# A change to a kernel

A Trainium2 kernel in raw Bass. Each change is traced through the code before it is run; then its result is given, and at the end why.

## The inputs

From the reference program:

~~~python
D_MODEL = 1024
BATCH = 1
SEQ = 1024
DEPTH = 1
DEC_BATCH = 8
DEC_SEQ = 8
PAST_LEN = 1024
PAGE_SIZE = 128
HG_HEADS = 4
HG_DK = 128
HG_DV = 128
HG_KW = HG_HEADS * HG_DK
HG_WIDTH = HG_HEADS * HG_DV
HG_CHUNK = 32
FOX_HEADS = 8
FOX_DH = 64
FOX_WIDTH = FOX_HEADS * FOX_DH
Q_BLOCK = 128
D_FF = 4 * D_MODEL
N_BRANCH = 2
N_MOD = 6
RMS_EPS = 1e-6
SPLIT_SIZES = (HG_KW, HG_KW, HG_WIDTH, HG_WIDTH, FOX_WIDTH, FOX_WIDTH, FOX_WIDTH, FOX_HEADS, N_BRANCH * D_MODEL)
IN_COLS = sum(SPLIT_SIZES)
SPLIT_IDX = [int(i) for i in np.cumsum(SPLIT_SIZES)[:-1]]
kernel_name = "hybrid_hgrn2_fox_adaln_step"
_drawn_inputs = setup_inputs
def setup_inputs(seed: int = 0) -> dict:
    key = jax.random.key(seed)
    ks = jax.random.split(key, 32)
    f32 = jnp.float32
    def nrm(k, shape, scale):
        return jax.random.normal(k, shape, f32) * scale
    n_pages = PAST_LEN // PAGE_SIZE
    n_used = DEC_BATCH * n_pages
    n_phys = n_used + max(1, n_used // 4)
    page_table = jax.random.permutation(ks[0], n_phys)[:n_used].reshape(DEC_BATCH, n_pages).astype(jnp.int32)
    return {
        'x_prompt': nrm(ks[1], (BATCH, SEQ, D_MODEL), 1.0),
        'x_sample': nrm(ks[2], (DEC_BATCH, DEC_SEQ, D_MODEL), 1.0),
        'c_prompt': nrm(ks[3], (BATCH, D_MODEL), 1.0),
        'c_sample': nrm(ks[4], (DEC_BATCH, D_MODEL), 1.0),
        'cache_k': nrm(ks[5], (DEPTH, n_phys, PAGE_SIZE, FOX_HEADS, FOX_DH), 1.0),
        'cache_v': nrm(ks[6], (DEPTH, n_phys, PAGE_SIZE, FOX_HEADS, FOX_DH), 1.0),
        'cache_logf': jax.nn.log_sigmoid(2.0 + nrm(ks[7], (DEPTH, n_phys, PAGE_SIZE, FOX_HEADS), 1.0)),
        'state_hgrn': nrm(ks[8], (DEPTH, DEC_BATCH, HG_HEADS, HG_DK, HG_DV), 0.5),
        'page_table': page_table,
        'ada_w': nrm(ks[9], (DEPTH, D_MODEL, N_MOD * D_MODEL), 0.5 * D_MODEL ** -0.5),
        'ada_b': nrm(ks[10], (DEPTH, N_MOD * D_MODEL), 0.02),
        'norm_mix_pre': 1.0 + nrm(ks[11], (DEPTH, D_MODEL), 0.02),
        'norm_mix_post': 1.0 + nrm(ks[12], (DEPTH, D_MODEL), 0.02),
        'norm_mlp_pre': 1.0 + nrm(ks[13], (DEPTH, D_MODEL), 0.02),
        'norm_mlp_post': 1.0 + nrm(ks[14], (DEPTH, D_MODEL), 0.02),
        'w_in': nrm(ks[15], (DEPTH, D_MODEL, IN_COLS), D_MODEL ** -0.5),
        'hgrn_lower_bounds': nrm(ks[16], (DEPTH + 1, HG_KW), 0.1),
        'hgrn_onorm': 1.0 + nrm(ks[17], (DEPTH, HG_DV), 0.02),
        'fox_b_f': 2.0 + nrm(ks[18], (DEPTH, FOX_HEADS), 0.1),
        'w_br_h': nrm(ks[19], (DEPTH, HG_WIDTH, D_MODEL), HG_WIDTH ** -0.5),
        'w_br_f': nrm(ks[20], (DEPTH, FOX_WIDTH, D_MODEL), FOX_WIDTH ** -0.5),
        'w_out': nrm(ks[21], (DEPTH, D_MODEL, D_MODEL), D_MODEL ** -0.5),
        'w_mlp_up': nrm(ks[22], (DEPTH, D_MODEL, D_FF), D_MODEL ** -0.5),
        'w_mlp_down': nrm(ks[23], (DEPTH, D_FF, D_MODEL), D_FF ** -0.5),
    }
def setup_inputs(seed=0):
    import zlib
    import numpy as np
    out = dict(_drawn_inputs(seed))
    spreads = {}
    factors = {'norm_mix_pre': 2.936,
     'norm_mix_post': 62.491,
     'norm_mlp_pre': 80.337,
     'norm_mlp_post': 113.319,
     'hgrn_onorm': 23.368,
     'cache_v': 2.953,
     'cache_logf': 64.0,
     'cache_k': 3.017}
    for name, (base, spread) in spreads.items():
        noise = np.random.default_rng([zlib.crc32(name.encode()), seed]).standard_normal(out[name].shape)
        drawn = base * np.exp(spread * noise) if base else spread * noise
        out[name] = __import__('jax').numpy.asarray(drawn.astype(out[name].dtype))
    for name, factor in factors.items():
        out[name] = (out[name] * factor).astype(out[name].dtype)
    return out
~~~

## The kernel

This version passes the check below. Parts that the changes do not touch are left out, as marked.

~~~python
from contextlib import ExitStack
import concourse.bass as bass
from concourse import mybir
F32 = mybir.dt.float32
F32R = mybir.dt.float32r
BF16 = mybir.dt.bfloat16
I32 = mybir.dt.int32
ALU = mybir.AluOpType
ACT = mybir.ActivationFunctionType
AX = mybir.AxisListType.X
P = 128
NEG = -1e30
EPS = 1e-6
HG_CHUNK = 32
def build_layer(nc, x_prompt, x_sample, c_prompt, c_sample, cache_k, cache_v, cache_logf, state_hgrn, page_table,
# ... lines 16 to 19 left out
    _, L, D = x_prompt.shape
    NB, LS, _ = x_sample.shape
    TS = NB * LS
    T = L + TS
    KD = D // P
    NT = L // P
    _, NPHYS, PAGE, FH, DH = cache_k.shape
    NPG = page_table.shape[1]
    PAST = NPG * PAGE
    HH, DK, DV = state_hgrn.shape[2:]
    HW, FW = HH * DK, FH * DH
# ... lines 31 to 33 left out
    G = FW // P
# ... lines 35 to 39 left out
    UT = MB // P
# ... lines 41 to 49 left out
    U_FF, U_FOX, U_HG = 0, 1, 1 + 3 * G
    U_MG = U_HG + 4 * HH
    U_OUT = U_MG + 2 * KD
    U_MLP = U_OUT + KD
# ... lines 54 to 73 left out
    with ExitStack() as ctx:
# ... lines 75 to 78 left out
        with nc.sbuf_tensor("x1_home", [P, KD * T], F32) as x1_home:
            pass
        h_hi = sb("h_hi", [P, KD, T], F32R)
        with nc.sbuf_tensor("x_cols", [P, KD, T], F32) as x_cols:
            pass
        h_lo = sb("h_lo", [P, KD, T], F32R)
# ... lines 85 to 118 left out
        with nc.sbuf_tensor("mix", [P, G + HH, T], F32) as mix:
# ... lines 120 to 122 left out
        with nc.sbuf_tensor("work_r", [P, WORK], F32R) as work_r:
# ... lines 124 to 139 left out
        psum = ctx.enter_context(nc.psum_tensor("psum", [P, 8 * 512], F32))
        def bank(i, a=0, b=512, rows=P):
# ... lines 142 to 144 left out
        def acc(slot):
            return psum[:, 1536 * slot + 512 - SIDE:1536 * slot + 512 - SIDE + T]
        raw_landed = [sem("raw_landed0"), sem("raw_landed1")]
        w_hi_ready, w_lo_ready = sem("w_hi_ready"), sem("w_lo_ready")
        unit_done, acc_read = sem("unit_done"), sem("acc_read")
        done_of = {e: sem(f"phase_done_{e}") for e in ("pe", "act", "dve", "pool")}
# ... lines 151 to 160 left out
        x_scaled, h_tr, h_raw, h_split = map(
            sem, ("x_scaled", "h_tr", "h_raw", "h_split"))
# ... lines 163 to 178 left out
        a_ready, a_masked, ds_ready, s_ready, ho_ready, ho_copied, hss_ready, hms_ready, hrstd, hn_ready = map(
            sem, ("a_ready", "a_masked", "ds_ready", "s_ready", "ho_ready", "ho_copied", "hss_ready", "hms_ready",
# ... lines 181 to 184 left out
        br_ready, br_read, br_added, mod_copied, mod_tr, mod_added, c_spread = map(
            sem, ("br_ready", "br_read", "br_added", "mod_copied", "mod_tr", "mod_added", "c_spread"))
# ... lines 187 to 195 left out
        stored, fin_sum, fin_scaled, fin_ready, fin_added, merged_split = map(
            sem, ("stored", "fin_sum", "fin_scaled", "fin_ready", "fin_added", "merged_split"))
        order = ("pe", "act", "dve", "pool")
        passed = sem("waits_passed")
        def past_waits(eng, me):
            eng.sem_inc(passed, 1)
        def phase_end(eng, me, k, wait=True):
            eng.drain().then_inc(done_of[me], 1)
            if not wait:
                return
            for o in order:
                if o != me:
                    eng.wait_ge(done_of[o], k)
        def split_hi(act, n, slot, landed, slot_free=False, home=None):
# ... lines 210 to 214 left out
        def split_lo(dve, n, slot, homes=None):
# ... lines 216 to 218 left out
        def number(base, per, it, j):
            return base + j + per * it, (base + j) % 2, 16 * ((base + j) // 2 + 1) + 16 * (per // 2) * it
# ... lines 221 to 228 left out
        def project(pe, n, slot, acc_no=None, acc_slot=None, acc_free=False, parts_ready=None):
            acc_no, acc_slot = (n, slot) if acc_no is None else (acc_no, acc_slot)
            pe.wait_ge(w_lo_ready, n + 1)
            pe.wait_ge(w_hi_ready, n + 1)
            if not (acc_free or (isinstance(n, int) and n < 2)):
                pe.wait_ge(acc_read, acc_no - 1)
            for k in range(KD):
                if parts_ready:
                    sem_of, before = parts_ready
                    pe.wait_ge(sem_of, before + k + 1)
                last = channel_tile(slot, acc_slot, k)
            last.then_inc(unit_done, 1)
# ... lines 241 to 288 left out
        merged = cut(0, KD, T)
# ... lines 290 to 332 left out
        LAST = U_MLP + 2 * UT * (NMB - 1)
# ... lines 334 to 352 left out
        def _(sp):
# ... lines 354 to 357 left out
            sp.sem_inc(raw_landed[0], 16)
# ... lines 359 to 374 left out
            for g in range(G):
                for j, off in enumerate((O_FK, O_FQ, O_FV)):
                    if g or j:
                        n, slot, _ = number(U_FOX, 0, 0, 3 * g + j)
# ... lines 379 to 383 left out
            def load_pages(page, dst, src, landed, part):
                for t in range(NPG // 2 * part, NPG // 2 * part + NPG // 2):
                    sp.dma_start(dst[:, t, :], src[bass.ds(page[t], 1), :, :].rearrange("a p n -> p (a n)"))\
# ... lines 387 to 393 left out
            sp.wait_ge(pv_done, NT * G)
            sp.wait_ge(kv_stored, 32 * G)
            sp.wait_ge(new_stashed, G)
            for part in range(2):
                load_pages(page, sK, ck_v, sk_landed, part)
            for e in order:
                sp.wait_ge(done_of[e], 2)
            with sp.Fori(0, NB - 1) as b:
# ... lines 402 to 406 left out
            load_heads(2, 4 * HH)
            with sp.Fori(0, KD // 2) as it:
                for dd in range(2):
                    for j in range(2):
                        n, slot, _ = number(U_MG, 4, it, 2 * dd + j)
                        load(n, slot, w_in_v[:, :, bass.ds((2 * it + dd) * P + (O_MG + j * D), P)])
# ... lines 413 to 425 left out
            for e in order:
                sp.wait_ge(done_of[e], 5)
# ... lines 428 to 434 left out
            def load_mlp(it, j):
                n, slot, _ = number(U_MLP, 2 * UT, it, j)
# ... lines 437 to 455 left out
            with sp.Fori(1, NMB) as it:
# ... lines 457 to 468 left out
        def _(pool):
# ... lines 470 to 509 left out
            for b in range(NB):
                pool.affine_select(out=neg_pick_s[:, :].rearrange("p (g j q) -> p g j q", j=4, q=LS),
                                   in_=neg_pick_s[:, :].rearrange("p (g j q) -> p g j q", j=4, q=LS),
                                   compare_op=ALU.not_equal, fill=-1.0, base=-FH * b,
                                   pattern=[[-2, G], [-1, 4], [0, LS]], channel_multiplier=1)
# ... lines 515 to 521 left out
            phase_end(pool, "pool", 1)
            pool.memset(scan_ones, 1.0).then_inc(ones_set, 1)
            for head in range(2):
                other = slice(64 * (1 - head), 64 * (1 - head) + 64)
                pool.memset(k_bias[head][other, :].bitcast(F32), 0.0)
# ... lines 527 to 532 left out
            def pick_heads(g):
                for head in range(2):
                    other = slice(64 * (1 - head), 64 * (1 - head) + 64)
                    pool.tensor_copy(q_pick[head][other, :],
                                     pick_cols[other, bass.ds(2 * g + head, 1)].broadcast_to([64, L]))
# ... lines 538 to 540 left out
            with pool.Fori(0, G // 2) as it:
                for gg in range(2):
                    g = 2 * it + gg
                    pool.wait_ge(acc_read, 6 * it + (U_FOX + 3 * gg + 3))
# ... lines 545 to 550 left out
                    for i in range(NB // G):
                        b = (NB // G) * g + i
# ... lines 553 to 562 left out
            pool.wait_ge(kv_stored, 32 * G)
# ... lines 564 to 569 left out
            phase_end(pool, "pool", 2)
# ... lines 571 to 581 left out
            with pool.Fori(1, NB) as b:
                value_pages(b, after=True)
            phase_end(pool, "pool", 3)
# ... lines 585 to 594 left out
            pool.sem_inc(states_free, 1)
            with pool.Fori(0, HH) as h:
# ... lines 597 to 617 left out
                pool.sem_inc(states_free, 1)
            phase_end(pool, "pool", 4)
            def load_br(d, slot):
                v = br_raw[slot].rearrange("p (k n) -> p k n", n=P)
                pool.dma_start(v[:, 0:HH, :], w_bh_v[:, :, bass.ds(d * P, P)]).then_inc(br_landed[slot], 16)
                pool.dma_start(v[:, HH:HH + G, :], w_bf_v[:, :, bass.ds(d * P, P)]).then_inc(br_landed[slot], 16)
# ... lines 624 to 627 left out
            pool.tensor_copy(c_wide[:, :, 0:NC], c_act[:, :].rearrange("p (c k) -> p k c", k=KD)).then_inc(c_spread, 1)
# ... lines 629 to 637 left out
            phase_end(pool, "pool", 5)
# ... lines 639 to 668 left out
            phase_end(pool, "pool", 6)
# ... lines 670 to 678 left out
            with pool.Fori(0, NMB - 1) as it:
# ... lines 680 to 693 left out
        def _(act):
            copy, ACTIVATE = nc.scalar.copy, nc.scalar.activation
            def hi(base, per, it, j):
                n, slot, landed = number(base, per, it, j)
                split_hi(act, n, slot, landed)
# ... lines 699 to 709 left out
            rows(V_L0, 2 * HH, hgrn_lower_bounds[0:2].rearrange("r (h p) -> (r h) p", p=P))
            act.dma_start(fox_b[:, :], fox_b_f.rearrange("a h -> h a")).then_inc(vecs_landed, 16)
            act.dma_start(ff_w, w_in_v[:, :, O_FF:O_FF + FH]).then_inc(vecs_landed, 16)
            act.sem_inc(w_hi_ready, 1)
# ... lines 714 to 726 left out
            for t in range(NT):
                if t == 4:
                    act.wait_ge(vecs_tr, 2)
                    ACTIVATE(vec[:, :], bank(6, 0, NV), ACT.Copy).then_inc(vecs_copied, 1)
                act.wait_ge(h_tr, t + 1)
                ACTIVATE(x_cols[:, :, P * t:P * t + P], psum[:, 1024 + 1024 * (t % 2):2048 + 1024 * (t % 2)]
                         .rearrange("p (k c) -> p k c", c=P), ACT.Copy).then_inc(h_copied, 1)
            split_hi(act, 1, 1, 16, slot_free=True)
            act.wait_ge(ada_used, KD)
            ACTIVATE(mod_rows, bank(0), ACT.Copy).then_inc(mod_step, 1)
            act.wait_ge(mod_step, 3)
            for d in range(KD):
                ACTIVATE(h_hi[:, d, 0:L], x_cols[:, d, 0:L], ACT.Identity, scale=pre1[:, d, 0:1],
                         bias=mod[:, d, 0:1]).then_inc(h_raw, 1)
                if d == 0:
                    act.wait_ge(hs_step, 2)
                    ACTIVATE(h_hi[:, :, L:T], junk[:, 0:KD * TS].rearrange("p (d t) -> p d t", t=TS), ACT.Copy)\
                        .then_inc(hs_step, 1)
            split_hi(act, 2, 0, 32, slot_free=True)
            ACTIVATE(lb[:, :], lb_diff[:, :], ACT.Sigmoid)
            ACTIVATE(omlb[:, :], lb_diff[:, :], ACT.Sigmoid, scale=-1.0)
            phase_end(act, "act", 1)
            act.wait_ge(unit_done, 1)
            for c in range(4):
                ACTIVATE(lf_T[:, FFT * c:FFT * c + FFT], bank(7, 0, FFT)[32 * c:32 * c + FH, :], ACT.Copy)
            act.drain().then_inc(acc_read, 1)
# ... lines 753 to 759 left out
            def rows_copy(g, i):
# ... lines 761 to 763 left out
                ACTIVATE(r_rows[i % 2], bank(7, 0, P), ACT.Copy).then_inc(r_copied, 1)
            def heads(it, first=False):
                for gg in range(2):
                    g = 2 * it + gg
                    for j, (dst, scale) in enumerate(((fkT, 1.0), (fqT, float(DH) ** -0.5), (fvT, 1.0))):
                        if first and gg == 0 and j < 2:
                            if j == 0:
                                hi(U_FOX, 6, it, 2)
                            else:
                                log_forget()
                        else:
                            hi(U_FOX, 6, it, 3 * gg + j + 1)
                        n, slot, _ = number(U_FOX, 6, it, 3 * gg + j)
                        act.wait_ge(unit_done, n + 1)
                        ACTIVATE(dst, acc(slot), ACT.Copy, scale=scale)
                        for head in range(2):
                            own, other = (slice(64 * x, 64 * x + 64) for x in (head, 1 - head))
                            if j == 0:
                                ACTIVATE(k_parts[head][own, 0:L], acc(slot)[own, 0:L], ACT.Copy)
                                ACTIVATE(k_bias[head][own, :], acc(slot)[own, 0:L], ACT.Copy)
                            if j == 1:
                                for rows in (own, other):
                                    ACTIVATE(q_hi[head][rows, 0:L], acc(slot)[own, 0:L], ACT.Copy, scale=scale)
                        act.drain().then_inc(acc_read, 1)
                    for a in range(17):
# ... lines 789 to 799 left out
                        if e >= 0:
# ... lines 801 to 804 left out
                            ACTIVATE(probsT[e % 2][:, m // 2:m, :].rearrange("p a b -> p (a b)"),
                                     psum[:, 2560:2560 + P * (m - m // 2)], ACT.Copy).then_inc(pt_copied, 1)
                    rows_copy(g, NT - 1)
                    act.wait_ge(new_stashed, g + 1)
            heads(0, first=True)
            with act.Fori(1, G // 2) as it:
                heads(it)
            act.wait_ge(lf_out_tr, 1)
            ACTIVATE(lf_out[:, 0:NT * FH], bank(6, 0, NT * FH), ACT.Copy)
            ACTIVATE(lf_out[0:TS, NT * FH:NT * FH + FH], bank(6, NT * FH, NT * FH + FH, rows=TS), ACT.Copy)
            act.drain().then_inc(lf_out_copied, 1)
            phase_end(act, "act", 2)
            def odd_keys(b):
                for t in range(1, NPG, 2):
                    act.wait_ge(sk_tr, 8 * b + (t + 1))
                    ACTIVATE(sKT[:, :, P * t:P * t + P], bank(5).rearrange("p (g c) -> p g c", c=P), ACT.Copy)\
                        .then_inc(sk_copied_act, 1)
            def sample(b, last=False):
# ... lines 823 to 828 left out
                ACTIVATE(sPT[:, 4:8, :].rearrange("p a b -> p (a b)"), bank(6), ACT.Copy).then_inc(spt_high, 1)
            odd_keys(0)
            with act.Fori(0, NB - 1) as b:
                sample(b)
            sample(NB - 1, last=True)
            phase_end(act, "act", 3)
            with act.Fori(0, HH) as h:
                hi(U_HG, 4, h, 1)
                act.wait_ge(unit_done, 4 * h + (U_HG + 1))
                a0 = acc(U_HG % 2)
                ACTIVATE(hK, a0, ACT.Sigmoid, scale=-1.0)
                ACTIVATE(hF, a0, ACT.Sigmoid)
                act.drain().then_inc(acc_read, 1)
                hi(U_HG, 4, h, 2)
                act.wait_ge(unit_done, 4 * h + (U_HG + 2))
                ACTIVATE(hQ, acc((U_HG + 1) % 2), ACT.Copy, scale=float(DK) ** -0.5).then_inc(acc_read, 1)
                act.wait_ge(f_ready, h + 1)
                ACTIVATE(hF, hF, ACT.Ln).then_inc(g_ready, 1)
                hi(U_HG, 4, h, 3)
                act.wait_ge(unit_done, 4 * h + (U_HG + 3))
                ACTIVATE(hV, acc(U_HG % 2), ACT.Copy).then_inc(acc_read, 1)
# ... lines 850 to 853 left out
                hi(U_HG, 4, h, 4)
                act.wait_ge(unit_done, 4 * h + (U_HG + 4))
                ACTIVATE(hS, acc((U_HG + 1) % 2), ACT.Silu).then_inc(acc_read, 1)
                for t in range(NT + 1):
                    r = P if t < NT else TS
                    act.wait_ge(ho_ready, (NT + 1) * h + t + 1)
                    ACTIVATE(h_otok[0:r, t, :], bank(4 + t % 2 if t < NT else 6, 0, P, rows=r), ACT.Copy).then_inc(ho_copied, 1)
                    act.drain()
# ... lines 862 to 876 stand in the diff
                        ACTIVATE(rows_T, bank(7, P, 4 * P, rows=KD * NC), ACT.Copy)
                        act.drain()
                        act.dma_start(rows_dram[:, 0:3, :], rows_T.rearrange("p (v x) -> p v x", x=P))\
                            .then_inc(rows_stored, 16)
# ... lines 881 to 892 stand in the diff
                split_hi(act, n, slot, landed, slot_free=True, home=out_hi[k])
            def token_squares(s, src, ready, cell, done):
                act.wait_ge(ready, s + 1)
                ACTIVATE(sq_out[0:token_rows(s), :], src, ACT.Square, scale=1.0 / 32.0, accum_out=cell)
                act.drain().then_inc(done, 1)
# ... lines 898 to 903 left out
            def high_part(s):
                act.wait_ge(h_tr, NT + s + 1)
                ACTIVATE(h_hi[:, :, token_cols(s)], h2_cols(s), ACT.Copy).then_inc(h2_hi, 1)
# ... lines 907 to 925 left out
            hi(U_MLP, 0, 0, 0)
            high_part(6)
            hi(U_MLP, 0, 0, 1)
# ... lines 929 to 932 left out
            phase_end(act, "act", 6)
            def mlp_block(it, first=False, last=False):
                for j in range(UT):
                    if not (first and j == 0):
                        hi(U_MLP, 2 * UT, it, j + 1)
                    n, slot, _ = number(U_MLP, 2 * UT, it, j)
                    act.wait_ge(unit_done, n + 1)
                    ACTIVATE(relu[j % 2], acc((U_MLP + j) % 2), ACT.Relu).then_inc(acc_read, 1)
                    act.drain().then_inc(relu_ready, 1)
                    ACTIVATE(u_hi[:, j, :], relu[j % 2], ACT.Square).then_inc(u_hi_ready, 1)
                    if first and j == 1:
                        act.wait_ge(rows_tr, 2)
                        ACTIVATE(post2_T, bank(7, 0, P, rows=KD * NC), ACT.Copy)
# ... lines 946 to 949 left out
                for j in range(UT):
                    hi(U_MLP, 2 * UT, it, UT + j + 1)
                    n, slot, _ = number(U_MLP, 2 * UT, it, UT + j)
                    for i in range(2):
                        act.wait_ge(*((down_half, UT * it + j + 1), (unit_done, n + 1))[i])
                        act.wait_ge(down_free, KD * it + (2 * j + i + 1))
                        ACTIVATE(down[i], acc((U_MLP + i) % 2), ACT.Copy).then_inc(acc_read, 1)
                        act.drain().then_inc(down_copied, 1)
            mlp_block(0, first=True)
            with act.Fori(1, NMB - 1) as it:
                mlp_block(it)
            mlp_block(NMB - 1, last=True)
            hi(LAST, 0, 0, UT + 1)
# ... lines 963 to 965 left out
            for j in (2, 3):
                n, slot, landed = number(LAST, 0, 0, UT + j)
# ... lines 968 to 976 left out
        def _(dve):
            v = nc.vector
            def lo(base, per, it, j):
                n, slot, _ = number(base, per, it, j)
                split_lo(dve, n, slot)
# ... lines 982 to 984 left out
            dve.sem_inc(w_lo_ready, 1)
            dve.sem_inc(o_copied, 1)
# ... lines 987 to 993 left out
            v.tensor_sub(lb_diff[:, :], vec[:, V_L0:V_L0 + HH], vec[:, V_L1:V_L1 + HH])
# ... lines 995 to 1003 left out
            def times_norm(dst, row, weight, plus_one):
                w = vec[:, weight:weight + KD].unsqueeze(2).broadcast_to([P, KD, NC])
                v.scalar_tensor_tensor(dst[:, :, :], mod[:, row * KD:row * KD + KD, :], 1.0 if plus_one else 0.0, w,
# ... lines 1007 to 1024 left out
            for d in range(KD):
# ... lines 1026 to 1028 left out
                if d == 0:
                    dve.wait_ge(hs_step, 3)
                    v.tensor_sub(h_lo[:, :, L:T], flat, h_hi[:, :, L:T].bitcast(F32))
                dve.wait_ge(h_raw, d + 1)
                v.tensor_sub(h_lo[:, d, 0:L], h_f32[d % 3][:, 0:L], h_hi[:, d, 0:L].bitcast(F32)).then_inc(h_split, 1)
# ... lines 1034 to 1036 left out
            phase_end(dve, "dve", 1)
# ... lines 1038 to 1055 left out
            def token_copy(g, i, src, dst):
                dve.wait_ge(tok_tr, 6 * g + i + 1)
                v.tensor_copy(dst, src).then_inc(tok_copied, 1)
            def mixed_block(g, i):
# ... lines 1060 to 1062 left out
                v.tensor_mul(mix[:, bass.ds(g, 1), P * i:P * i + P].rearrange("p a b -> p (a b)"),
                             bank(6, 0, P), r_rows[i % 2]).then_inc(o_copied, 1)
            def heads(it, first=False):
                for gg in range(2):
                    g = 2 * it + gg
                    for j in range(3):
                        if first and gg == 0 and j < 2:
                            if j == 0:
                                lo(U_FOX, 6, it, 2)
                            else:
                                log_forget()
                        else:
                            lo(U_FOX, 6, it, 3 * gg + j + 1)
                        if j < 2:
                            dve.wait_ge(acc_read, 6 * it + (U_FOX + 3 * gg + j + 1))
                            for head in range(2):
                                own, other = (slice(64 * x, 64 * x + 64) for x in (head, 1 - head))
                                if j == 0:
                                    v.tensor_sub(k_parts[head][other, 0:L], fkT[own, 0:L],
                                                 k_parts[head][own, 0:L].bitcast(F32))
                                else:
                                    v.tensor_sub(q_pick[head][own, :], fqT[own, 0:L],
                                                 q_hi[head][own, 0:L].bitcast(F32))
# ... lines 1086 to 1118 left out
            heads(0, first=True)
            with dve.Fori(1, G // 2) as it:
# ... lines 1121 to 1128 left out
            phase_end(dve, "dve", 2)
# ... lines 1130 to 1150 left out
            def mixed(b):
                dve.wait_ge(so_tr, b + 1)
                for i in range(2):
                    last = v.tensor_copy(
                        mix[64 * i:64 * i + 64, 0:G, bass.ds(b * LS + L, LS)],
# ... lines 1156 to 1158 left out
            def sample(b, first=False, last=False, before_last=False):
# ... lines 1160 to 1163 left out
                if not first:
# ... lines 1165 to 1178 left out
            sample(0, first=True)
            with dve.Fori(1, NB - 2) as b:
# ... lines 1181 to 1184 left out
            phase_end(dve, "dve", 3)
# ... lines 1186 to 1189 left out
            def head(h, last=False):
                dve.wait_ge(acc_read, 4 * h + (U_HG + 1))
# ... lines 1192 to 1196 left out
                lo(U_HG, 4, h, 2)
                dve.wait_ge(g_ready, h + 1)
                v.tensor_tensor_scan(hB, reset[:, :], hF, 0.0, ALU.mult, ALU.add).then_inc(b_ready, 1)
                lo(U_HG, 4, h, 3)
# ... lines 1201 to 1212 left out
                lo(U_HG, 4, h, 4)
# ... lines 1214 to 1251 left out
                dve.drain().then_inc(s_new_ready, 1)
                dve.wait_ge(hss_ready, h + 1)
                v.tensor_scalar(h_ms, h_ms, 1.0 / DV, EPS, ALU.mult, ALU.add).then_inc(hms_ready, 1)
                dve.wait_ge(hrstd, h + 1)
                v.tensor_tensor(h_otok[:, 0:NT, :], h_otok[:, 0:NT, :],
# ... lines 1257 to 1264 stand in the diff
                    v.scalar_tensor_tensor(mixed_head[:, a:b], src, vec[:, V_ON:V_ON + 1], hS[:, a:b], ALU.mult,
                                           ALU.mult).then_inc(ho_mixed, 1)
            lo(U_HG, 4, 0, 1)
            with dve.Fori(0, HH - 1) as h:
                head(h)
            head(HH - 1, last=True)
# ... lines 1271 to 1280 stand in the diff
                        times_norm(post1, 2, V_P1, False)
                        times_norm(pre2, 4, V_N2, True)
                        dve.drain().then_inc(rows_calc, 1)
# ... lines 1284 to 1292 stand in the diff
                    at = 8 * it + (NM1 + 4 * dd)
                    dve.wait_ge(mod_tr, 2 * it + dd + 2)
# ... lines 1295 to 1306 stand in the diff
                split_lo(dve, n, slot, homes=(out_hi[k], out_lo[k]))
            split_out(2)
            times_norm(post2, 5, V_P2, False)
            dve.drain().then_inc(rows_calc, 1)
            for k in range(3, KD):
# ... lines 1312 to 1314 left out
            def y_normed(s):
# ... lines 1316 to 1319 left out
                v.scalar_tensor_tensor(y_tok[s % 3][0:r, :], psum[0:r, y_out(s):y_out(s) + 1024], stat[0:r, s:s + 1],
                                       rows_for(s)[0][0:r, :], ALU.mult, ALU.mult).then_inc(acc_read, 1)
# ... lines 1322 to 1333 left out
            def low_part(s):
                dve.wait_ge(h2_hi, s + 1)
                v.tensor_sub(h_lo[:, :, token_cols(s)], h2_cols(s), h_hi[:, :, token_cols(s)].bitcast(F32))\
# ... lines 1337 to 1363 left out
            lo(U_MLP, 0, 0, 0)
            x1_normed(7)
            low_part(6)
            lo(U_MLP, 0, 0, 1)
# ... lines 1368 to 1375 left out
            phase_end(dve, "dve", 6)
            def mlp_block(it, first=False, last=False):
                for j in range(UT):
                    if not (first and j == 0):
                        lo(U_MLP, 2 * UT, it, j + 1)
# ... lines 1381 to 1388 left out
                for j in range(UT):
                    lo(U_MLP, 2 * UT, it, UT + j + 1)
            mlp_block(0, first=True)
            with dve.Fori(1, NMB - 1) as it:
# ... lines 1393 to 1413 left out
            lo(LAST, 0, 0, UT + 1)
            dve.wait_ge(down_free, 2 + KD * (NMB - 1))
            dve.wait_ge(rows_landed, 16 * 4 * (NB + 1))
            for d in range(KD):
                if d in (1, 2):
                    n, slot, _ = number(LAST, 0, 0, UT + d + 1)
# ... lines 1420 to 1428 left out
        def _(pe):
            mm, tr = nc.tensor.matmul, nc.tensor.transpose
# ... lines 1431 to 1435 left out
            def mod_tile(k):
                pe.wait_ge(ada_landed[k % 6], 16 * (k // 6) + 16)
                for c in range(4):
                    last = mm(bank(0)[32 * c:32 * c + 32, :], c_pad[:, k, :], ada_ring[k % 6][:, 512 * c:512 * c + 512],
# ... lines 1440 to 1477 left out
            for d in range(KD):
                pe.wait_ge(h_split, d + 1)
                for c in range(4):
                    last = mm(bank(7, 0, FFT)[32 * c:32 * c + FH, :], ff_w[:, d, :],
# ... lines 1482 to 1485 left out
            phase_end(pe, "pe", 1)
            def heads(it, first=False):
                for gg in range(2):
                    g = 2 * it + gg
                    def four(src, dst, first):
                        for t in range(4):
                            last = tr(bank(dst, P * t, P * t + P), src[:, P * (first + t):P * (first + t) + P],
                                      ident[:, :])
                        last.then_inc(tok_tr, 1)
                    def scores(a):
# ... lines 1496 to 1501 left out
                        for c, e in pieces:
                            out = psum[:, at + c:at + e]
                            mm(out, q_hi[j][:, queries], k_parts[j][:, c:e], start=True, stop=False)
                            last = mm(out, q_pick[j][:, queries], k_bias[j][:, c:e], start=False, stop=(e < n))
                        last = mm(psum[:, at + n - P:at + n], ident_b[:, :], causal_neg[:, :], start=False, stop=True)
                        last.then_inc(scores_ready, 1)
                    def mixed_values(i):
# ... lines 1509 to 1515 left out
                        for j in range(2):
                            last = mm(bank(7, 0, P)[DH * j:DH * j + DH, :],
# ... lines 1518 to 1523 left out
                        for kb in range(i + 1):
                            for j in range(2):
                                rows = slice(DH * j, DH * j + DH)
                                last = mm(bank(6, 0, P)[rows, :], f_vtok[:, kb, rows], probsT[j][:, kb, :],
# ... lines 1528 to 1540 left out
                    for j in range(2):
                        n, slot, _ = number(U_FOX, 6, it, 3 * gg + j)
                        if not (first and gg == 0 and j == 0):
                            project(pe, n, slot, acc_free=(j == 0 or first and gg == 0))
                    pe.wait_ge(acc_read, 6 * it + (U_FOX + 3 * gg + 1))
# ... lines 1546 to 1548 left out
                    n, slot, _ = number(U_FOX, 6, it, 3 * gg + 2)
                    project(pe, n, slot)
# ... lines 1551 to 1553 left out
                    pe.wait_ge(acc_read, 6 * it + (U_FOX + 3 * gg + 3))
# ... lines 1555 to 1572 left out
            heads(0, first=True)
            with pe.Fori(1, G // 2) as it:
                heads(it)
            pe.wait_ge(o_copied, NT * G + 1)
# ... lines 1577 to 1586 left out
            phase_end(pe, "pe", 2)
            def keys(b):
                for t in range(NPG):
# ... lines 1590 to 1593 left out
                    for g in range(G):
                        last = tr(bank(4 + t % 2, P * g, P * g + P), sK[:, t, P * g:P * g + P], ident[:, :])
                    last.then_inc(sk_tr, 1)
            def by_pair(out, weights, moving, start, stop):
                for g in range(G):
                    last = mm(out[32 * g:32 * g + 32, :], weights(g), moving(g), start=start, stop=stop)
                return last
            def scores(b, first=False):
# ... lines 1602 to 1604 left out
                for c in range(2):
                    by_pair(bank(c), lambda g: sQ[:, g, :], lambda g: sKT[:, g, 512 * c:512 * c + 512], True, False)
                    mm(bank(c), pick, d_two[:, 512 * c:512 * c + 512], start=False, stop=True)
                if not first:
# ... lines 1609 to 1611 left out
                mm(new, ident_b[:, :], sNeg, start=False, stop=False)
                mm(new, pick, d_two[:, PAST:PAST + LS].unsqueeze(1).broadcast_to([P, NB, LS]), start=False,
# ... lines 1614 to 1618 left out
            def sample(b, first=False, last_one=False):
                if not last_one:
# ... lines 1621 to 1626 left out
                if not first:
                    output_columns(b - 1)
                pe.drain().then_inc(sp_tr, 1)
                if not last_one:
# ... lines 1631 to 1643 left out
            scores(0, first=True)
            sample(0, first=True)
            with pe.Fori(1, NB - 1) as b:
                sample(b)
            sample(NB - 1, last_one=True)
# ... lines 1649 to 1655 stand in the diff
                pe.wait_ge(acc_read, 4 * h + (U_HG + 3))
                for t in range(NT):
                    tr(psum[:, 1536 + P * t:1536 + P * t + P], hV[:, P * t:P * t + P], ident[:, :])
                tr(bank(5, 0, P, rows=TS), hV[:, L:T], ident[:, :]).then_inc(hv_tr, 1)
                pe.wait_ge(acc_read, 4 * h + (U_HG + 4))
# ... lines 1661 to 1666 left out
                for t in range(NT + 1):
                    if t < NT:
# ... lines 1669 to 1671 left out
                        mm(bank(2 + t % 2, 0, P), hN[:, cols], hQ[:, cols], start=True, stop=True).then_inc(a_ready, 1)
# ... lines 1673 to 1675 left out
                        mm(bank(t % 2), h_kdtok[:, t, :], v_by_chunk[:, t % 2, :, :].rearrange("p c v -> p (c v)"),
                           start=True, stop=True).then_inc(ds_ready, 1)
                    e = t - 1
                    if e >= 0:
# ... lines 1680 to 1684 left out
                        if e >= 2:
                            pe.wait_ge(ho_copied, (NT + 1) * h + e - 1)
                        mm(bank(4 + e % 2, 0, P), a_mask[e % 2], h_vtok[:, e, :], start=True, stop=False)
                        for i in range(CP):
                            last = mm(bank(4 + e % 2, 0, P)[32 * i:32 * i + 32, :],
# ... lines 1690 to 1692 left out
                mm(bank(2, 0, TS, rows=TS), hN[:, L:T], hQ[:, L:T], start=True, stop=True).then_inc(a_ready, 1)
                pe.wait_ge(masked_ready, h + 1)
                pe.wait_ge(s_ready, NCH * h + NCH)
                for b in range(NB):
                    last = mm(psum[:, P * b:P * b + P], kd_by_b[:, b, :], h_vtok[0:TS, NT, :], start=True, stop=True)
                last.then_inc(sds_ready, 1)
                pe.wait_ge(a_masked, (NT + 1) * h + NT + 1)
                pe.wait_ge(s0_landed, 16 * h + 16)
                past_waits(pe, "pe")
                mm(bank(6, 0, P, rows=TS), a_mask_s, h_vtok[0:TS, NT, :], start=True, stop=False)
                for b in range(NB):
# ... lines 1704 to 1713 stand in the diff
                for t in range(NT):
                    last = tr(psum[:, 3072 + P * t:3072 + P * t + P], h_otok[:, t, :], ident[:, :])
                last.then_inc(ho_tr, 1)
                pe.wait_ge(ho_mixed, 2 * h + 1)
# ... lines 1718 to 1728 stand in the diff
                        pe.wait_ge(ada_rest_landed[i % 2], 32 * d + (16 * (i // 2) + 16))
                        if i == 0:
                            pe.wait_ge(mod_copied, d + 1)
                        for k in (2 * i, 2 * i + 1):
                            for c in range(4):
# ... lines 1734 to 1740 stand in the diff
                        pe.wait_ge(acc_read, n)
                        for k in range(KD):
# ... lines 1743 to 1763 stand in the diff
                        for i, rows in enumerate((post1[:, :, :], pre2[:, :, :], mod[:, 3 * KD:4 * KD, :])):
                            last = tr(bank(7, P + P * i, 2 * P + P * i, rows=KD * NC), rows.rearrange("p d i -> p (d i)"),
                                      ident[:, :])
                        last.then_inc(rows_tr, 1)
                    branch(1)
# ... lines 1769 to 1775 stand in the diff
            def out_step(s, k):
                tok = slice(P * ORDER[s], P * ORDER[s] + token_rows(s))
                for m, weights in ((h_hi, (out_hi[k], out_lo[k])), (h_lo, (out_hi[k],))):
                    for w in weights:
                        for a in (0, 512):
                            last = mm(psum[0:token_rows(s), y_out(s) + a:y_out(s) + a + 512], m[:, k, tok], w[:, a:a + 512],
                                      start=(k == 0 and m is h_hi and w is out_hi[k]),
                                      stop=(k == KD - 1 and m is h_lo))
                return last
            def h2_transposed(s):
                r = token_rows(s)
                pe.wait_ge(h2_raw, s + 1)
                if s < 2:
                    pe.wait_ge(acc_read, U_OUT + s + 3)
                else:
                    pe.wait_ge(h_split, KD + (s - 1 if s < NT else s))
                for d in range(KD):
                    last = tr(h2_cols(s)[:, d, :], y_tok[s % 3][0:r, P * d:P * d + P], ident[0:r, 0:r])
                last.then_inc(h_tr, 1)
            for k in range(KD):
                pe.wait_ge(merged_split, k + 1)
                pe.wait_ge(w_lo_ready, U_OUT + k + 1)
                pe.wait_ge(w_hi_ready, U_OUT + k + 1)
                for s in range(4):
                    last = out_step(s, k)
                    if k == KD - 1:
                        last.then_inc(y_ready, 1)
                if 0 < k < KD - 1:
                    last.then_inc(unit_done, 1)
            for e in ("act", "dve", "pool"):
                pe.wait_ge(done_of[e], 5)
            half_way = {5: 1, 6: 3, 7: 5, 8: 6}
            at_end = {4: 0, 5: 2, 6: 4}
            for s in range(4, NT + 1):
                pe.wait_ge(acc_read, U_OUT + (s - 3 if s < 6 else s - 1))
# ... lines 1811 to 1820 left out
            def up_piece(j, i):
                a, b = PIECES[i]
                slot = (U_MLP + j) % 2
                for k in range(KD):
                    wh, wl = (w[:, slot, P * k:P * k + P] for w in (w_hi, w_lo))
                    for w, m in ((wh, h_hi), (wh, h_lo), (wl, h_hi)):
                        last = mm(acc(slot)[:, a:b], w, m[:, k, a:b], start=(k == 0 and w is wh and m is h_hi),
# ... lines 1828 to 1833 left out
            pe.wait_ge(acc_read, U_OUT + 8)
# ... lines 1835 to 1838 left out
            pe.wait_ge(acc_read, U_OUT + 9)
# ... lines 1840 to 1844 left out
            phase_end(pe, "pe", 6, wait=False)
# ... lines 1846 to 1850 left out
            def up_units(it, first=0):
                for j in range(first, UT):
                    n, slot, _ = number(U_MLP, 2 * UT, it, j)
                    project(pe, n, slot, acc_no=3 * UT * it + (ACC_MLP + j), acc_slot=(U_MLP + j) % 2)
# ... lines 1855 to 1857 left out
            def down_units(it):
                for j in range(UT):
                    n, slot, _ = number(U_MLP, 2 * UT, it, UT + j)
                    splits_ready(n)
                    for i in range(2):
                        pe.wait_ge(acc_read, 3 * UT * it + (ACC_MLP + UT + 2 * j + i - 1))
                        out = acc((U_MLP + i) % 2)
                        for k in range(UT):
# ... lines 1866 to 1869 left out
                            for w, m in ((wh, u_hi), (wh, u_lo), (wl, u_hi)):
                                for a, b in PIECES:
                                    product = mm(out[:, a:b], w, m[:, k, a:b],
# ... lines 1873 to 1875 left out
            up_units(0, first=2)
            down_units(0)
            with pe.Fori(1, NMB - 1) as it:
# ... lines 1879 to 1881 left out
            def last_down(d, out, pieces, first=False):
                for k in range(UT):
                    if first:
# ... lines 1885 to 1887 left out
                    for w, m in ((wh, u_hi), (wh, u_lo), (wl, u_hi)):
                        for a, b, c in pieces:
                            last = mm(out[:, a:b], w, m[:, k, c:c + b - a], start=(k == 0 and w is wh and m is u_hi),
# ... lines 1891 to 1899 left out
            pe.wait_ge(acc_read, 3 * UT * (NMB - 1) + (ACC_MLP + UT - 1))
            for d in range(KD):
# ... lines 1902 to 1905 left out
                last_down(d, first_out(d), [(0, 512, 0)], first=(d == 0)).then_inc(down_half, 1)
            pe.wait_ge(acc_read, 3 * UT * (NMB - 1) + (ACC_MLP + UT))
# ... lines 1908 to 1941 left out
~~~

## The check

Each version is built for the chip and then run in the instruction-level simulator with its race detector on. The run must end, and the outputs must be finite and agree with the reference within bounds. A version can fail by a data race, a semaphore race, a deadlock, NaN or inf, wrong values, a read of memory that it has not written, or a refusal by the build. The simulator fills memory that was never written with NaN and refuses most reads of bytes that still belong to an earlier tile.

## Change 1, to the kernel above

~~~diff
--- before.py
+++ after.py
@@ -862,15 +862,17 @@
                     ACTIVATE(hF[0:r, P * (t % 2):P * (t % 2) + P], h_otok[0:r, t, :],
                              ACT.Square, accum_out=h_ms[0:r, t:t + 1])
                 act.drain().then_inc(hss_ready, 1)
+            hi(U_MG, 0, 0, 1)
             phase_end(act, "act", 4)
             act.sem_inc(mod_copied, 1)
-            def merge_pair(it, last=False):
+            def merge_pair(it, first=False, last=False):
                 for dd in range(2):
                     for j, dst in enumerate((gate_h, gate_f)):
-                        hi(U_MG, 4, it, 2 * dd + j + 1)
+                        if not (first and dd == 0 and j == 0):
+                            hi(U_MG, 4, it, 2 * dd + j + 1)
                         n, slot, _ = number(U_MG, 4, it, 2 * dd + j)
                         act.wait_ge(unit_done, n + 1)
-                        ACTIVATE(dst, acc(0), ACT.Sigmoid).then_inc(acc_read, 1)
+                        ACTIVATE(dst, acc(1 if first and dd == 0 and j == 0 else 0), ACT.Sigmoid).then_inc(acc_read, 1)
                     if last and dd:
                         hi(U_OUT, 0, 0, 1)
                         act.wait_ge(rows_tr, 1)
@@ -881,12 +883,15 @@
                     act.wait_ge(ada_used, 8 * it + (KD + 4 * dd + 4))
                     act.wait_ge(mod_tr, 2 * it + dd + 1)
                     ACTIVATE(mod_cols, bank(6, 0, P), ACT.Copy).then_inc(mod_copied, 1)
+                    if last and dd:
+                        for d in range(KD - 1):
+                            ACTIVATE(h_hi[:, d, :], merged[:, d, :], ACT.Copy).then_inc(h_raw, 1)
                     act.wait_ge(br_added, 2 * it + dd + 1)
-            with act.Fori(0, KD // 2 - 1) as it:
+            merge_pair(0, first=True)
+            with act.Fori(1, KD // 2 - 1) as it:
                 merge_pair(it)
             merge_pair(KD // 2 - 1, last=True)
-            for d in range(KD):
-                ACTIVATE(h_hi[:, d, :], merged[:, d, :], ACT.Copy).then_inc(h_raw, 1)
+            ACTIVATE(h_hi[:, KD - 1, :], merged[:, KD - 1, :], ACT.Copy).then_inc(h_raw, 1)
             phase_end(act, "act", 5)
             for k in range(2, KD):
                 n, slot, landed = number(U_OUT, 0, 0, k)
@@ -1257,8 +1262,7 @@
                                 h_ms[:, 0:NT].unsqueeze(2).broadcast_to([P, NT, DV]), ALU.mult)
                 v.tensor_scalar(h_otok[0:TS, NT, :], h_otok[0:TS, NT, :], h_ms[0:TS, NT:NT + 1], None, ALU.mult)
                 dve.drain().then_inc(hn_ready, 1)
-                if not last:
-                    lo(U_HG, 4, h, 5)
+                lo(U_HG, 4, h, 5)
                 mixed_head = mix[:, bass.ds(h + G, 1), :].rearrange("p a b -> p (a b)")
                 for i, (a, b, src) in enumerate(((L, T, bank(2, 0, TS)), (0, L, psum[:, 3072:3072 + L]))):
                     dve.wait_ge(ho_tr, 2 * h + i + 1)
@@ -1271,10 +1275,14 @@
             phase_end(dve, "dve", 4)
             dve.sem_inc(mod_added, 1)
             dve.sem_inc(br_read, 1)
-            def merge_pair(it, last=False):
+            def merged_low(d):
+                dve.wait_ge(h_raw, KD + d + 1)
+                v.tensor_sub(h_lo[:, d, :], merged[:, d, :], h_hi[:, d, :].bitcast(F32)).then_inc(merged_split, 1)
+            def merge_pair(it, first=False, last=False):
                 for dd in range(2):
                     d = 2 * it + dd
-                    lo(U_MG, 4, it, 2 * dd + 1)
+                    if not (first and dd == 0):
+                        lo(U_MG, 4, it, 2 * dd + 1)
                     lo(U_MG, 4, it, 2 * dd + 2)
                     dst = merged[:, bass.ds(d, 1), :].rearrange("p a b -> p (a b)")
                     if last and dd:
@@ -1284,9 +1292,11 @@
                     for j, (out, gate) in enumerate(((dst, gate_h), (gate_f, gate_f))):
                         if last and dd and j:
                             lo(U_OUT, 0, 0, 1)
+                            for e in range(3):
+                                merged_low(e)
                         dve.wait_ge(acc_read, 4 * it + (U_MG + 2 * dd + j + 1))
                         dve.wait_ge(br_ready, 4 * it + (2 * dd + j + 1))
-                        v.tensor_mul(out, acc(1), gate).then_inc(br_read, 1)
+                        v.tensor_mul(out, acc(j if first and dd == 0 else 1), gate).then_inc(br_read, 1)
                     dve.drain()
                     v.tensor_add(dst, dst, gate_f)
                     dve.drain().then_inc(br_added, 1)
@@ -1295,12 +1305,12 @@
                     v.tensor_tensor(mod[:, bass.ds(at, 4), :], bank(7, 0, P).rearrange("p (m x) -> p m x", x=32)[:, :, 0:NC],
                                     vec[:, bass.ds(at, 4)].unsqueeze(2).broadcast_to([P, 4, NC]), ALU.add)\
                         .then_inc(mod_added, 1)
-            with dve.Fori(0, KD // 2 - 1) as it:
+            merge_pair(0, first=True)
+            with dve.Fori(1, KD // 2 - 1) as it:
                 merge_pair(it)
             merge_pair(KD // 2 - 1, last=True)
-            for d in range(KD):
-                dve.wait_ge(h_raw, KD + d + 1)
-                v.tensor_sub(h_lo[:, d, :], merged[:, d, :], h_hi[:, d, :].bitcast(F32)).then_inc(merged_split, 1)
+            for d in range(3, KD):
+                merged_low(d)
             phase_end(dve, "dve", 5)
             def split_out(k):
                 n, slot, _ = number(U_OUT, 0, 0, k)
@@ -1649,7 +1659,7 @@
             output_columns(NB - 1)
             phase_end(pe, "pe", 3)
             pe.wait_ge(hg_zeroed, 1)
-            def head(h, last_one=False):
+            def head(h):
                 for j in range(1, 4):
                     n, slot, _ = number(U_HG, 4, h, j)
                     project(pe, n, slot)
@@ -1704,10 +1714,9 @@
                     last = mm(bank(6, 0, P, rows=TS), q_by_b[:, b, :], s_states[:, b, :], start=False,
                               stop=(b == NB - 1))
                 last.then_inc(ho_ready, 1)
-                if not last_one:
-                    pe.wait_ge(ho_copied, (NT + 1) * h + NT)
-                    n, slot, _ = number(U_HG, 4, h, 4)
-                    project(pe, n, slot)
+                pe.wait_ge(ho_copied, (NT + 1) * h + NT)
+                n, slot, _ = number(U_HG, 4, h, 4)
+                project(pe, n, slot)
                 pe.wait_ge(hn_ready, h + 1)
                 past_waits(pe, "pe")
                 tr(bank(2, 0, TS), h_otok[0:TS, NT, :], ident[0:TS, 0:TS]).then_inc(ho_tr, 1)
@@ -1718,11 +1727,9 @@
             project(pe, U_HG, U_HG % 2)
             with pe.Fori(0, HH - 1) as h:
                 head(h)
-            head(HH - 1, last_one=True)
-            phase_end(pe, "pe", 4)
-            pe.wait_ge(c_spread, 1)
-            pe.sem_inc(mod_tr, 1)
-            def merge_pair(it, last_pair=False):
+            head(HH - 1)
+            phase_end(pe, "pe", 4, wait=False)
+            def merge_pair(it, first_pair=False, last_pair=False):
                 for dd in range(2):
                     d = 2 * it + dd
                     def mod_pair(i):
@@ -1734,7 +1741,7 @@
                                 last = mm(bank(6, 0, P)[32 * c:32 * c + 32, :], c_wide[:, k, :],
                                           ada_rest[i % 2][:, k % 2, P * c:P * c + P], start=(k == 0), stop=(k == KD - 1))
                         last.then_inc(ada_used, 1)
-                    def gate(j):
+                    def gate(j, pairs=True):
                         n, slot, _ = number(U_MG, 4, it, 2 * dd + j)
                         pe.wait_ge(w_lo_ready, n + 1)
                         pe.wait_ge(w_hi_ready, n + 1)
@@ -1743,21 +1750,35 @@
                             last = channel_tile(slot, 0, k)
                             if k == KD - 1:
                                 last.then_inc(unit_done, 1)
-                            if k % 4 == 3:
+                            if pairs and k % 4 == 3:
                                 mod_pair(2 * j + k // 4)
                     def branch(j):
                         w_br = br_raw[dd].rearrange("p (k n) -> p k n", n=P)
                         if j == 0:
                             pe.wait_ge(br_landed[dd], 32 * it + 32)
-                        pe.wait_ge(br_read, 4 * it + (2 * dd + j + 1))
+                        if not (first_pair and dd == 0):
+                            pe.wait_ge(br_read, 4 * it + (2 * dd + j + 1))
                         for k in range(4):
                             for a, b in PIECES:
-                                last = mm(acc(1)[:, a:b], w_br[:, 4 * j + k, :], mix[:, (G, 0)[j] + k, a:b],
+                                last = mm(acc(j if first_pair and dd == 0 else 1)[:, a:b], w_br[:, 4 * j + k, :], mix[:, (G, 0)[j] + k, a:b],
                                           start=(k == 0), stop=(k == 3))
                         last.then_inc(br_ready, 1)
-                    gate(0)
-                    branch(0)
-                    gate(1)
+                    if first_pair and dd == 0:
+                        gate(1, pairs=False)
+                        pe.wait_ge(c_spread, 1)
+                        pe.sem_inc(mod_tr, 1)
+                        for e in ("act", "dve", "pool"):
+                            pe.wait_ge(done_of[e], 4)
+                        mod_pair(0)
+                        mod_pair(1)
+                        pe.wait_ge(acc_read, U_MG + 2)
+                        branch(0)
+                        mod_pair(2)
+                        mod_pair(3)
+                    else:
+                        gate(0)
+                        branch(0)
+                        gate(1)
                     if last_pair and dd:
                         pe.wait_ge(mod_added, d + 1)
                         pe.wait_ge(rows_calc, 1)
@@ -1769,7 +1790,8 @@
                     pe.wait_ge(mod_copied, d + 2)
                     pe.wait_ge(mod_added, d + 1)
                     tr(bank(7, 0, P), mod_cols, ident[:, :]).then_inc(mod_tr, 1)
-            with pe.Fori(0, KD // 2 - 1) as it:
+            merge_pair(0, first_pair=True)
+            with pe.Fori(1, KD // 2 - 1) as it:
                 merge_pair(it)
             merge_pair(KD // 2 - 1, last_pair=True)
             phase_end(pe, "pe", 5, wait=False)
~~~

### Trace

1. Hunks in order.
   - ACT: `hi(U_MG, 0, 0, 1)` moves before phase end 4. The first pair reads gate 0 from `acc(1)`. Seven `h_hi` copies move into the last pair, and pair 0 is peeled.
   - DVE, head: `lo(U_HG, 4, h, 5)` now also runs for the last head.
   - DVE, merge: adds `merged_low`, skips the first `lo`, multiplies from `acc(j)` when `first and dd == 0`, and runs `merged_low(0..2)` inside the last pair.
   - PE, head: unit 29 is projected at the end of the last head. Phase end 4 has `wait=False`.
   - PE, merge: `gate` gets `pairs`. `branch` drops the `br_read` wait and targets `acc(j)` for d=0. The d=0 sequence is new, and pair 0 is peeled.

2. Constants: G=4, HH=4, KD=8, NT=8, so U_FOX=1, U_HG=13, U_MG=29, U_OUT=45. The value of `SIDE` is in left-out lines. `acc(0)` starts in bank 0 and `acc(1)` starts 1536 columns later; with T=1088 the two do not overlap.

3. Unit numbering at the seam. For h=3, `number(U_HG, 4, h, 4)` gives n=13+4+12=29, slot (17)%2=1, which is unit U_MG. `project` with default `acc_slot` writes `acc(1)`, and ACT reads `acc(1)` for gate 0. These agree. `hi(U_HG, 4, 3, 4)` and `lo(U_HG, 4, 3, 4)` already split unit 29, so `w_hi_ready` and `w_lo_ready` reach 30 as `project` wants.

4. Does unit 30 get split exactly once per engine? On ACT, `number(U_MG,0,0,1)` is n=30, slot 0, landed 16*16=256, and the j=0 `hi` of the first pair is skipped. On DVE, `lo(U_HG,4,3,5)` is n=13+5+12=30, slot 18%2=0, and `lo(U_MG,4,0,1)` is skipped. Both counts continue at 31. ACT issues its `hi` after `hss_ready`, the same relative place as the next head's `hi` in a middle trip, so DVE's `lo` after `hn_ready` finds it coming.

5. Could phase 4 hang now that PE does not wait? PE increments `done_of["pe"]` through its drain after the second `ho_tr`. ACT, DVE and pool each increment their own before waiting. ACT then does `sem_inc(mod_copied, 1)`, waits `unit_done` 30 (PE has projected unit 29), reads `acc(1)` into `gate_h`, and brings `acc_read` to 30. PE's `gate(1)` has n=30 and waits `acc_read` >= 30, which arrives. No cycle here.

6. Does `gate(1, pairs=False)` overwrite `bank(2)` while DVE still reads it for `ho_mixed`? `acc_read` reaching 30 comes from an ACT instruction after ACT's `phase_end(act, "act", 4)`, which waited on DVE's drain. That closes the question for `acc(0)`. For bank 6, the explicit `pe.wait_ge(done_of[e], 4)` stands before `mod_pair(0)`.

7. `mod_pair(0)` waits `mod_copied` >= 1, given by ACT. `c_wide` is ready by `c_spread`. The `mod_tr` increment of 1 now comes later but still before any PE transpose increment. `mix` for `branch(0)` is written by DVE before done 4.

8. `branch(0)` at d=0 writes `acc(0)`. The gate sigmoid of unit 30 must have left it: `pe.wait_ge(acc_read, U_MG + 2)` is 31, ACT's `gate_f`. Ordered. `branch(1)` writes `acc(1)`; unit 29 there was read at `acc_read` 30. Ordered as well, so both skipped `br_read` waits look covered as far as the branch writes themselves go.

9. Who reads the `branch(0)` product, and who next writes `acc(0)`? DVE at j=0: `dve.wait_ge(br_ready, 1)`, then `v.tensor_mul(out, acc(0), gate_h).then_inc(br_read, 1)`, taking `br_read` from 1 to 2. The next PE writer is `gate(0)` at dd=1: `channel_tile(slot, 0, k)` writes `acc(0)` with `start` at k=0. In the old code branch products lived only in `acc(1)`, and gates only in `acc(0)`.

10. Every PE wait between `br_ready` 1 and that write:
    - `mod_pair(2)`, `mod_pair(3)`: `ada_rest_landed` DMA counts.
    - `branch(1)`: no `br_read` wait for dd=0, and `br_landed` is only tested for j=0.
    - `mod_copied` >= 2: ACT's copy of `mod_cols` follows `ada_used` >= 12 and `mod_tr` >= 1. ACT waits on `br_added` only after that copy.
    - `mod_added` >= 1: DVE's initial `sem_inc`, issued before the pair. The increment after the multiply is the second.
    - `gate(0)`, n=31: `w_lo_ready` >= 32 comes from `lo(U_MG,4,0,2)`, issued on DVE before the multiplies. `w_hi_ready` >= 32 is ACT's `hi` before `gate_f`. `acc_read` >= 31 is `gate_f` itself.

    None of them follows DVE's j=0 multiply.

11. Could a hidden line close it? The diff context and printed lines cover `mod_pair`, `gate`, `branch` and the tail of the pair without a gap. `channel_tile` is unseen, but it gets only `(slot, acc_slot, k)` and no unit number or semaphore value. Pool's refill of `ada_rest` is unseen too; nothing printed ties it to `br_read`.

12. Does a later wait rescue it? `branch(0)` at dd=1 waits `br_read` >= 3, but that comes after the eight channel tiles have overwritten `acc(0)`. PE and DVE are independent queues, and the Trainium skill's PSUM page says two engines on one bank and quadrant at once collide and the hardware does not arbitrate. The read of `acc(0)` by DVE and the write by PE are therefore unordered. In time DVE would often finish first, since PE has two mod pairs, a branch and a transpose in between, but no semaphore says so.

13. Middle trips, it=1: `acc(1)` holds all branches, `branch(j)` waits `br_read` >= 5, 6 and so on, and gates touch `acc(0)` alone. That is the old scheme and is ordered.

14. Last pair: can `merged_low(0..2)` hang? They wait `h_raw` 9..11. ACT produces those after its `mod_copied` increment, which needs `ada_used` 40 from `gate(1)` and `mod_tr` 8, that is 1 plus the transposes of d=0..6. PE's `branch(1)` needs `br_read` 16, given by DVE's j=0 multiply, which precedes `merged_low`. No cycle.

15. Is `h_hi` overwritten while a gate reads it? `ada_used` 40 comes from `mod_pair(3)`, issued after k=7 of the last gate, and matmuls complete in program order. `merged` for d<=6 was complete by `br_added` 7. Ordered. `h_lo` follows through `h_raw`.

16. Weighing: numbering, splits, phase ends and the last pair hold. The one fault is at d=0 to d=1: the `br_read` wait was dropped, while `acc(0)` now carries a branch product that DVE reads and PE's next gate overwrites. A happens-before race detector should report it at `gate(0)` of dd=1. Values may well be right in a timed run, so a race report is the forecast first failure.

Verdict before the run: it fails with a data race (chance of passing: 8 in 100).

### Result

The version failed with a data race.

~~~text
PsumBankConflict: PSUM bank conflict (core 0): PE WRITE(psum) and the earlier DVE READ(psum) both use PSUM bank 0, partitions 0-31, and nothing orders them: the earlier instruction is DVE instruction #715 and engine PE is only synchronized with DVE instructions through #714.
Prior Instruction I-5210 : DVE TensorTensor wait:S[br_ready]>=1 out=[dt.float32@work_set:[[16320, 128], [1, 1088]]] in=[dt.float32@psum_set+224:[[4096, 128], [1, 1088]], dt.float32@work_set+10752:[[16320, 128], [1, 1088]]] op=AluOpType.mult  update:S[br_read]++1
Current Instruction I-9880 :  PE Matmult wait:S[acc_read]>=31 out=[dt.float32@psum_set+224:[[4096, 128], [1, 288]]] in=[dt.float32r@h_hi_set:[[8704, 128], [1, 288]], dt.float32r@w_hi_set+1024:[[2048, 128], [1, 128]]] start_tensor_calc=True stop_tensor_calc=False tile_size=(128, 128) tile_position=(0, 0) 
~~~

## Trying a fix

Step 10 found this: `gate(0)` of dd=1 waits `acc_read` >= 31 while DVE #715 reads bank 0; PE knows #714. It needs `br_read` >= 2. Same slip: `merged_low(0)` precedes DVE's last PSUM reads, yet admits `out_step`; `mod_added` >= 9 restores that order.

~~~diff
--- before.py
+++ after.py
@@ -1776,4 +1776,5 @@
                         mod_pair(2)
                         mod_pair(3)
+                        pe.wait_ge(br_read, 2)
                     else:
                         gate(0)
@@ -1796,4 +1797,5 @@
             merge_pair(KD // 2 - 1, last_pair=True)
             phase_end(pe, "pe", 5, wait=False)
+            pe.wait_ge(mod_added, KD + 1)
             def out_step(s, k):
                 tok = slice(P * ORDER[s], P * ORDER[s] + token_rows(s))
~~~

DVE's first multiply needs only `acc_read` 30 and `br_ready` 1, both given before the new wait; the third `br_read` increment needs `branch(1)`, which follows it. The ninth `mod_added` needs `mod_tr` 9, given by PE's last transpose, and comes after the last multiply. Neither wait closes a cycle. The remaining risk is a further fault, likely in left-out lines, behind the new early `h_hi` and `h_lo` writes. A pass is likely. Chance of passing: 85 in 100.

The patched version passed the check.

The patched version passed; it was not run on a chip. `br_read` >= 2 cures the reported race, but also holds `branch(1)`. "needs only" is loose about queue order: DVE's multiply also stands behind `lo(U_MG, 4, 0, 2)`. `y_out` is left out, but `out_step` keeps four sums of 1024 columns open at once, from partition 0, which fill all 4096 columns of `psum`; so it does meet DVE's late reads. No run tested that hunk alone. The wait holds `out_step` from k=0 on, so none of k=0, 1 and 2 can start before DVE's last reads, though the early copies and splits stay.

## Why change 1 failed

The deciding rule, from the message, is that two engines' accesses to one PSUM bank and quadrant must be ordered. Before the change, branch products stayed in `acc(1)` and gates in `acc(0)`, and each branch waited on `br_read`.

A chip is exposed too: by the Trainium skill's PSUM page, colliding reads return wrong data, and a late multiply would read gate sums. Timing may hide it.

The trace in hindsight. The forecast was right. Steps 9 and 10 decided it, naming the pair that the message reports; the offset 224 also settles step 2's start of `acc(0)`.

Step 16 goes too far where it says that "the last pair hold". Step 14 tested that pair for a hang and step 15 for its `h_hi` and `h_lo` writes; neither looked at DVE's last PSUM reads. `merged_split` used to rise only after the last multiply from `acc(1)` and the last add from bank 7. After the change, `out_step` could start with `br_read` at 16, not 17, and `mod_added` at 8, not 9. The patched version waits for 9, which follows both reads in DVE's queue. So step 16 is also false in calling the fault at d=0 to d=1 the only one. This second race follows from the printed lines, as the four open sums cover every bank, but no message reports it: the failing run stopped earlier.

To carry over. When a peeled trip moves a product into another accumulator, or a consumer's signal is raised earlier, list each PSUM region's last reader on the other engine and find a wait by the next writer that counts that very read or a later compute instruction or drain in the reader's queue, directly or through another engine that has waited for it.
